# Two-layer hybrid block: three attention branches, gated mixing, residual output

A Trainium2 kernel in Tile, and a series of changes to it. Each change is traced through the code, then its result is given.

For each of two layers the kernel normalises 256 tokens, projects them with weights split into a high and a low float32r part, and runs attention branches a, b and c whose gated outputs are mixed and added to `xr`. `Stream` loads weight blocks ahead of use by DMA, TensorE multiplies and transposes into PSUM, and VectorE, ScalarE and GpSimd do the rest. `piece` runs one projection as a fill, then `lag.step()` runs one stage of every queued list in queue order, and then the first stage of a new task. Tiles with one tag share the slots of that tag, for example tag `t` with two PSUM banks and tag `big4` with one SBUF slot. Waits follow the order in which the code writes the accesses to a tile, so a read is ordered only behind writes that stand before it.

## The inputs

The reference program's inputs, by name, type and shape:

~~~text
x: float32 [1, 256, 1024]
positions: int32 [1, 256]
norm_g: float32 [2, 1024]
w_in: float32 [2, 1024, 6540]
q_norm_a: float32 [2, 64]
k_norm_a: float32 [2, 64]
q_norm_b: float32 [2, 64]
k_norm_b: float32 [2, 64]
q_norm_c: float32 [2, 64]
k_norm_c: float32 [2, 64]
cmp_pos: float32 [2, 32, 64]
cmp_k_w1: float32 [2, 2048, 128]
cmp_k_w2: float32 [2, 128, 64]
cmp_v_w1: float32 [2, 2048, 128]
cmp_v_w2: float32 [2, 128, 64]
w_br_a: float32 [2, 384, 1024]
w_br_b: float32 [2, 256, 1024]
w_br_c: float32 [2, 256, 1024]
w_out: float32 [2, 1024, 1024]
~~~

## The kernel

This version passes the check below.

~~~python
import math
from contextlib import ExitStack
import numpy as np
import concourse.bass as bass
import concourse.tile as tile
from concourse import mybir
from concourse._compat import with_exitstack
F32 = mybir.dt.float32
F32R = mybir.dt.float32r
I32 = mybir.dt.int32
AF = mybir.ActivationFunctionType
ALU = mybir.AluOpType
AX = mybir.AxisListType
PSUM = bass.MemoryType.PSUM
P = 128
S = 256
D = 1024
L = 2
KT = D // P
HD = 64
EPS = 1e-6
BIG = 1e30
NCMP = 15
QA, KA, VA, ZA = 0, 384, 768, 1152
QB, KCB, VCB, GB, ZB = 1536, 1792, 1856, 2176, 2188
QC, KC, VC, ZC = 2444, 2700, 2956, 3212
GATE = 3468
C_ID, C_MC, C_MA, C_MX, C_RV, C_END = 0, 128, 512, 896, 928, 930
F_FR, F_PI, F_END = 0, 16, 16 + 16 * 5
def const_array():
    c = np.zeros((P, C_END), np.float32)
    p = np.arange(P)[:, None]
    c[:, C_ID:C_MC] = np.eye(P, dtype=np.float32)
    for off, q0, nk in ((0, 0, 128), (128, 128, 256)):
        d = q0 + p - np.arange(nk)[None]
        c[:, C_MC + off:C_MC + off + nk] = np.where(d >= 0, 0.0, BIG)
        m = ((d >= 0) & (d <= 128)).astype(int) + ((d >= 0) & (d % 4 == 0)) + ((d >= 0) & (d % 16 == 0))
        c[:, C_MA + off:C_MA + off + nk] = np.where(m > 0, -np.log(np.maximum(m, 1)), BIG)
    j = np.arange(16)[None]
    for t in range(2):
        ok = (16 * j + 31 <= t * 128 + p) & (j < NCMP)
        c[:, C_MX + 16 * t:C_MX + 16 * t + 16] = np.where(ok, 0.0, BIG)
        c[:, C_RV + t:C_RV + t + 1] = (t * 128 + p >= 31) * 0.5
    return c
def freq_array():
    f = np.float32(500000.0) ** (-np.arange(8, dtype=np.float32) / np.float32(8))
    c = np.zeros((P, F_END), np.float32)
    c[:, :F_PI] = np.tile(f, 2)[None]
    c[:, F_PI:] = np.repeat(np.array(inv_two_pi_parts(), np.float32), 16)[None]
    return c
WO = ((0, 3), (3, 6), (6, 8))
def weight_blocks():
    out = []
    for l in range(L):
        def cols(key, *rs):
            for h in range(2):
                out.append(((key, l, h), [('w_in', l, 4 * h, 4 * h + 4, rs)]))
        cols("b0", (QB, QB + 320))
        cols("b1", (VCB + 64, VCB + 128), (VCB + 192, VCB + 256), (VCB + 128, VCB + 192),
             (VCB + 256, VCB + 320), (VCB, VCB + 64), (GB, GB + 12))
        cols("zb", (ZB, ZB + 256))
        for i in range(3):
            cols(f"a{i}", (QA + 384 * i, QA + 384 * i + 384))
        for i in range(2):
            cols(f"c{i}", (QC + 384 * i, QC + 384 * i + 384))
        cols("za", (ZA, ZA + 384))
        cols("zc", (ZC, ZC + 256))
        for i in range(8):
            cols(f"g{i}", (GATE + 256 * i, GATE + 256 * i + 256))
        for i in range(4):
            c0 = GATE + 2 * D + 256 * i
            cols(f"gc{i}", (c0, c0 + 256))
            r = ((256 * i, 256 * i + 256),)
            out.append((("bra", l, i), [('w_br_a', l, 0, 3, r)]))
            out.append((("brbc", l, i), [('w_br_b', l, 0, 2, r), ('w_br_c', l, 0, 2, r)]))
        for h in range(2):
            for i, (k0, k1) in enumerate(WO):
                out.append((("wo", l, h, i), [('w_out', l, k0, k1, ((512 * h, 512 * h + 512),))]))
    return out
def block_shape(b):
    return sum(p[3] - p[2] for p in b[1]), sum(r[1] - r[0] for r in b[1][0][4])
NPART = 5
def inv_two_pi_parts():
    from fractions import Fraction
    x = Fraction(10 ** 69, 6283185307179586476925286766559005768394338798750211641949889184615632)
    out = []
    for _ in range(NPART):
        q = Fraction(2) ** (math.floor(math.log2(float(x))) - 11)
        v = (x // q) * q
        out.append(float(v))
        x -= v
    return out
@with_exitstack
def hybrid_kernel(ctx, tc, x, norm_g, pos, rowsin, gbin, cmp_k_w1, cmp_k_w2, cmp_v_w1, cmp_v_w2, wst, cst, frq, out):
    nc = tc.nc
    V, A, G, T = nc.vector, nc.scalar, nc.gpsimd, nc.tensor
    cp = ctx.enter_context(tc.tile_pool(name="cp", bufs=1))
    wp = ctx.enter_context(tc.tile_pool(name="wp", bufs=1))
    sp = ctx.enter_context(tc.tile_pool(name="sp", bufs=2))
    ps_mm = ctx.enter_context(tc.tile_pool(name="ps_mm", bufs=3, space=PSUM))
    ps_s = ctx.enter_context(tc.tile_pool(name="ps_s", bufs=2, space=PSUM))
    ps_t = ctx.enter_context(tc.tile_pool(name="ps_t", bufs=2, space=PSUM))
    ps_o = ctx.enter_context(tc.tile_pool(name="ps_o", bufs=1, space=PSUM))
    def mmps(name):
        return ps_mm.tile([P, 512], F32, tag="mm", name=name)
    def tps(name):
        return ps_t.tile([P, 512], F32, tag="t", name=name)
    xr = cp.tile([P, 2, D], F32, name="xr")
    cs = cp.tile([P, C_END], F32, name="cs")
    rows = cp.tile([44, P], F32, name="rows")
    posi = cp.tile([P, 2], I32, name="posi")
    gbc = cp.tile([P, 6, L, 16], F32, name="gbc")
    xv = x.rearrange("b (t p) d -> p (b t) d", p=P)
    nc.sync.dma_start(out=xr[:, 0, :], in_=xv[:, 0, :])
    fq = cp.tile([P, F_END], F32, name="fq")
    nc.scalar.dma_start(out=posi, in_=pos)
    nc.scalar.dma_start(out=fq, in_=frq)
    nc.scalar.dma_start(out=cs, in_=cst)
    nc.scalar.dma_start(out=rows, in_=rowsin)
    nc.scalar.dma_start(out=gbc.rearrange("p a b c -> p (a b c)"), in_=gbin.partition_broadcast(P))
    GQ = {"a": 0, "b": 1, "c": 2}
    GK = {"a": 3, "b": 4, "c": 5}
    ngb = {}
    def load_ngb(l):
        ngb[l] = sp.tile([P, D], F32, tag="big4", bufs=1, name=f"ngb{l}")
        nc.sync.dma_start(out=ngb[l], in_=norm_g[l].partition_broadcast(P))
    ident = cs[:, C_ID:C_ID + P]
    class Stream:
        def __init__(self, ahead):
            self.items, self.done, self.out, self.ahead = weight_blocks(), 0, {}, ahead
            self.pos = {b[0]: i for i, b in enumerate(self.items)}
            self.off, o = [], 0
            for b in self.items:
                kt, n = block_shape(b)
                self.off.append(o)
                o += P * kt * n
        def emit(self, i):
            key = self.items[i][0]
            kt, n = block_shape(self.items[i])
            m, o = kt * n, self.off[i]
            nm = "_".join(str(z) for z in key)
            raw = wp.tile([P, 1536], F32, tag="raw", bufs=3, name="raw_" + nm)
            nc.sync.dma_start(out=raw[:, :m], in_=wst[o:o + P * m].rearrange("(p m) -> p m", p=P))
            hi = wp.tile([P, 1536], F32R, tag="hi", bufs=5, name="hi_" + nm)
            lo = wp.tile([P, 1536], F32R, tag="lo", bufs=5, name="lo_" + nm)
            A.activation(hi[:, :m], raw[:, :m], AF.Copy)
            V.tensor_tensor(lo[:, :m], raw[:, :m], hi[:, :m].bitcast(F32), ALU.subtract)
            self.out[key] = (hi[:, :m].rearrange("p (k n) -> p k n", k=kt),
                             lo[:, :m].rearrange("p (k n) -> p k n", k=kt))
        def get(self, key):
            self.upto(self.pos[key] + 1 + self.ahead)
            return self.out[key]
        def upto(self, want):
            while self.done < min(want, len(self.items)):
                self.emit(self.done)
                self.done += 1
    ws = Stream(2)
    tb = cp.tile([P, 2, 16], F32, name="tb")
    ts = cp.tile([P, 2, 16], F32, name="ts")
    ctab = cp.tile([P, 6, L, 2, 16], F32, name="ctab")
    stab = cp.tile([P, 6, L, 2, 16], F32, name="stab")
    def rope_tables():
        posf = sp.tile([P, 2], F32, tag="rp_p", bufs=1, name="posf")
        V.tensor_copy(posf, posi)
        def tmp(name, w=16, dt=F32):
            return sp.tile([P, w], dt, tag="rp_" + name, bufs=1, name="rp_" + name)
        ang = tmp("ang")
        V.tensor_tensor(ang.rearrange("p (t j) -> p t j", t=2),
                        fq[:, F_FR:F_FR + 16].rearrange("p (t j) -> p t j", t=2),
                        posf.unsqueeze(2).broadcast_to([P, 2, 8]), ALU.mult)
        ah = tmp("ah", dt=F32R)
        V.tensor_copy(ah, ang)
        al = tmp("al")
        V.tensor_tensor(al, ang, ah.bitcast(F32), ALU.subtract)
        n = NPART * 16
        pr, rd = [sp.tile([P, 2 * S], F32, tag="f2", bufs=3, name="rp_" + z)[:, :2 * n] for z in ("pr", "rd")]
        parts = fq[:, F_PI:F_END].rearrange("p (i j) -> p i j", i=NPART)
        for o, a in ((0, ah.bitcast(F32)), (n, al)):
            V.tensor_tensor(pr[:, o:o + n].rearrange("p (i j) -> p i j", i=NPART),
                            a.unsqueeze(1).broadcast_to([P, NPART, 16]), parts, ALU.mult)
        magic = 1.5 * 2.0 ** 23
        def minus_fraction(x, y):
            V.tensor_scalar(y, x, magic, None, ALU.add)
            V.scalar_tensor_tensor(x, y, magic, x, ALU.subtract, ALU.subtract)
        minus_fraction(pr, rd)
        minus_fraction(pr, rd)
        tu = tmp("tu", 32)
        V.tensor_reduce(tu[:, 0:16], pr.rearrange("p (i j) -> p j i", j=16), AX.X, ALU.add)
        V.tensor_scalar(tu[:, 16:32], tu[:, 0:16], 0.25, None, ALU.add)
        r2 = tmp("r2", 32)
        minus_fraction(tu, r2)
        minus_fraction(tu, r2)
        lim = 3.1415925
        V.tensor_scalar(tu, tu, 2 * math.pi, lim, ALU.mult, ALU.min)
        V.tensor_scalar(tu, tu, -lim, None, ALU.max)
        for o, dst in ((0, ts), (16, tb)):
            A.activation(dst[:, :, 8:16], tu[:, o:o + 16].rearrange("p (t j) -> p t j", t=2), AF.Sin)
        V.tensor_copy(tb[:, :, 0:8], tb[:, :, 8:16])
        V.tensor_scalar(ts[:, :, 0:8], ts[:, :, 8:16], -1.0, None, ALU.mult)
        gl = gbc.rearrange("p i l d -> p (i l) d")
        cv = ctab.rearrange("p i l t d -> p (i l) t d")
        sv = stab.rearrange("p i l t d -> p (i l) t d")
        n = 6 * L
        def mul(dst, tab, g, w):
            V.tensor_tensor(dst, tab.unsqueeze(1).broadcast_to([P, n, 2, w]),
                            g.unsqueeze(2).broadcast_to([P, n, 2, w]), ALU.mult)
        mul(cv, tb, gl, 16)
        mul(sv[:, :, :, 0:8], ts[:, :, 0:8], gl[:, :, 8:16], 8)
        mul(sv[:, :, :, 8:16], ts[:, :, 8:16], gl[:, :, 0:8], 8)
    gcol = cp.tile([P, 44], F32, name="gcol")
    def gain_columns():
        for r in range(2):
            G.memset(rows[0:12, r * HD:r * HD + 16], 1.0)
        pt = tps("pt_rows")
        T.transpose(pt[:, :44], rows, ident[:44, :44])
        V.tensor_scalar(gcol[:, 0:6], pt[:, 0:6], -0.125, None, ALU.mult)
        V.tensor_copy(gcol[:, 6:44], pt[:, 6:44])
    def gvec(i, l):
        return gcol[:, 2 * i + l:2 * i + l + 1]
    halfneg = cp.tile([P, 16], F32, name="halfneg")
    G.memset(halfneg, -0.5)
    warm = cp.tile([P, 1], F32, name="warm")
    A.activation(warm, halfneg[:, 0:1], AF.Tanh)
    def rstd(dst, ss, n, width):
        V.tensor_scalar(dst, ss, 1.0 / width, EPS, ALU.mult, ALU.add)
        G.tensor_tensor(dst, dst, halfneg[:, :n], ALU.pow)
    xh = cp.tile([P, KT, S], F32R, name="xh")
    xl = cp.tile([P, KT, S], F32R, name="xl")
    def norm_x(l, t):
        nm = f"{l}_{t}"
        ss = sp.tile([P, 2], F32, tag="nx_ss", name="nss" + nm)
        for h in range(2):
            junk = sp.tile([P, 512], F32, tag="xn", bufs=3, name=f"junk{nm}_{h}")
            A.activation(junk, xr[:, t, h * 512:(h + 1) * 512], AF.Square, accum_out=ss[:, h:h + 1])
        r = sp.tile([P, 1], F32, tag="nx_r", name="nr" + nm)
        V.tensor_tensor(r, ss[:, 0:1], ss[:, 1:2], ALU.add)
        rstd(r, r, 1, D)
        for h in range(2):
            xn = sp.tile([P, 512], F32, tag="xn", bufs=3, name=f"xn{nm}_{h}")
            sl = slice(h * 512, (h + 1) * 512)
            V.scalar_tensor_tensor(xn, xr[:, t, sl], r, ngb[l][:, sl], ALU.mult, ALU.mult)
            pt = tps(f"ptx{nm}_{h}")
            for j in range(4):
                T.transpose(pt[:, j * P:(j + 1) * P], xn[:, j * P:(j + 1) * P], ident)
            pv = pt.rearrange("p (k n) -> p k n", k=4)
            dh = xh[:, 4 * h:4 * h + 4, t * P:(t + 1) * P]
            A.activation(dh, pv, AF.Copy)
            V.tensor_tensor(xl[:, 4 * h:4 * h + 4, t * P:(t + 1) * P], pv, dh.bitcast(F32), ALU.subtract)
    def proj_tok(l, key, n, t):
        pt = mmps(f"pj_{key}_{l}_{t}")
        for h in range(2):
            wh, wl = ws.get((key, l, h))
            for j in range(4):
                k = 4 * h + j
                a, b = xh[:, k, t * P:(t + 1) * P], xl[:, k, t * P:(t + 1) * P]
                T.matmul(pt[:, :n], a, wh[:, j], start=(k == 0), stop=False)
                T.matmul(pt[:, :n], a, wl[:, j], start=False, stop=False)
                T.matmul(pt[:, :n], b, wh[:, j], start=False, stop=(k == KT - 1))
        return pt
    def proj_feat(l, key, f0, nf, nm):
        pt = mmps(nm)
        w = [ws.get((key, l, h)) for h in range(2)]
        for f in range(nf):
            fs = slice((f0 + f) * P, (f0 + f + 1) * P)
            o = pt[:, f * S:(f + 1) * S]
            for k in range(KT):
                wh, wl = w[k // 4]
                T.matmul(o, wh[:, k % 4, fs], xh[:, k], start=(k == 0), stop=False)
                T.matmul(o, wh[:, k % 4, fs], xl[:, k], start=False, stop=False)
                T.matmul(o, wl[:, k % 4, fs], xh[:, k], start=False, stop=(k == KT - 1))
        return pt[:, :nf * S]
    def norm_rope(l, t, ps, segs, nm):
        n = sum(s[1] for s in segs)
        sq = sp.tile([P, 384], F32, tag="xn", bufs=3, name="sq" + nm)
        A.activation(sq[:, :n * HD], ps, AF.Square)
        r = sp.tile([P, 6], F32, tag="qr", name="qr" + nm)
        V.tensor_reduce(r[:, :n], sq[:, :n * HD].rearrange("p (h d) -> p h d", d=HD), AX.X, ALU.add)
        rstd(r[:, :n], r[:, :n], n, HD)
        qn = sp.tile([P, 6, HD], F32, tag="qn", bufs=3, name="qn" + nm)
        V.tensor_tensor(qn[:, :n], ps.rearrange("p (h d) -> p h d", d=HD),
                        r[:, :n].unsqueeze(2).broadcast_to([P, n, HD]), ALU.mult)
        ra = sp.tile([P, 6, 16], F32, tag="ra", bufs=1, name="ra" + nm)
        rb = sp.tile([P, 6, 16], F32, tag="rb", name="rb" + nm)
        for h0, hn, gi in segs:
            hs = slice(h0, h0 + hn)
            G.tensor_tensor(ra[:, hs], qn[:, hs, 0:16],
                            ctab[:, gi, l, t].unsqueeze(1).broadcast_to([P, hn, 16]), ALU.mult)
            for o in (0, 8):
                G.tensor_tensor(rb[:, hs, o:o + 8], qn[:, hs, 8 - o:16 - o],
                                stab[:, gi, l, t, o:o + 8].unsqueeze(1).broadcast_to([P, hn, 8]), ALU.mult)
        G.tensor_tensor(qn[:, :n, 0:16], ra[:, :n], rb[:, :n], ALU.add)
        return qn
    def unit(nm, qT, kT, vv, mask, po, prow, gate=None, first=True, last=True):
        sls = (slice(0, 128), slice(128, 384))
        hold = {}
        def scores():
            st = ps_s.tile([P, 512], F32, tag="s", name="s_" + nm)
            T.matmul(st[:, 0:128], qT[:, 0:128], kT[:, 0:128], start=True, stop=True)
            T.matmul(st[:, 128:384], qT[:, 128:256], kT, start=True, stop=True)
            m = sp.tile([P, 2], F32, tag="m", bufs=4, name="m_" + nm)
            den = sp.tile([P, 2], F32, tag="den", bufs=4, name="den_" + nm)
            pe = sp.tile([P, 384], F32, tag="pe", bufs=3, name="pe_" + nm)
            for t, sl in enumerate(sls):
                V.tensor_tensor_reduce(pe[:, sl], st[:, sl], mask[:, sl], 1.0, 3e38, ALU.add, ALU.min, m[:, t:t + 1])
            for t, sl in enumerate(sls):
                A.activation(pe[:, sl], pe[:, sl], AF.Exp, bias=m[:, t:t + 1], scale=-1.0, accum_out=den[:, t:t + 1])
            r = sp.tile([P, 2], F32, tag="r", bufs=4, name="r_" + nm)
            V.reciprocal(r, den)
            if gate is not None:
                V.tensor_tensor(r, r, gate, ALU.mult)
            for t, sl in enumerate(sls):
                V.tensor_scalar(pe[:, sl], pe[:, sl], r[:, t:t + 1], None, ALU.mult)
            hold["pe"] = pe
        def turn():
            pe = hold["pe"]
            pt = tps("pt_" + nm)
            for i in range(3):
                T.transpose(pt[:, i * P:(i + 1) * P], pe[:, i * P:(i + 1) * P], ident)
            pT = sp.tile([P, 384], F32, tag="pT", bufs=2, name="pT_" + nm)
            A.activation(pT, pt[:, :384], AF.Copy)
            hold["pT"] = pT
        def values():
            pT = hold["pT"]
            o = po()
            T.matmul(o[prow:prow + 64, 0:256], vv(0), pT[:, 0:256], start=first, stop=False)
            T.matmul(o[prow:prow + 64, 128:256], vv(1), pT[:, 256:384], start=False, stop=last)
        return [scores, turn, values]
    class Lag:
        def __init__(self):
            self.q = []
        def add(self, stages):
            self.q.append(list(stages))
        def step(self):
            for st in self.q:
                st.pop(0)()
            self.q = [st for st in self.q if st]
    mC, mA = cs[:, C_MC:C_MC + 384], cs[:, C_MA:C_MA + 384]
    for l in range(L):
        LN = f"l{l}"
        load_ngb(l)
        if l == 0:
            ws.upto(1)
            rope_tables()
        norm_x(l, 0)
        if l == 0:
            nc.sync.dma_start(out=xr[:, 1, :], in_=xv[:, 1, :])
        w1t = sp.tile([P, 2, 16, P], F32, tag="gt", bufs=1, name="w1" + LN)
        w2t = sp.tile([P, 2, HD], F32, tag="w2", bufs=1, name="w2" + LN)
        qTb = sp.tile([HD, 4, S], F32, tag="qTb", bufs=1, name="qTb" + LN)
        kTb = sp.tile([HD, 2, S], F32, tag="kTb", bufs=1, name="kTb" + LN)
        kc2 = sp.tile([P, 2, P], F32, tag="kc2", bufs=1, name="kc2" + LN)
        vb = sp.tile([P, 2, 2, HD], F32, tag="vb", bufs=1, name="vb" + LN)
        gs = sp.tile([P, 2, 3, 4], F32, tag="gs", bufs=1, name="gs" + LN)
        kct = sp.tile([HD, 16], F32, tag="kct", bufs=1, name="kct" + LN)
        vct = sp.tile([NCMP, HD], F32, tag="vct", bufs=1, name="vct" + LN)
        silz = sp.tile([P, 7, S], F32, tag="silz", bufs=1, name="silz" + LN)
        ogt = [sp.tile([P, 2, n, S], F32R, tag=tg, bufs=1, name=f"og{n}{tg}{LN}")
               for n, tg in ((3, "oga"), (2, "ogb"))]
        where = [(0, 0), (0, 1), (0, 2), (1, 0), (1, 1), (2, 0), (2, 1)]
        def b0(t):
            pj = proj_tok(l, "b0", 320, t)
            qn = norm_rope(l, t, pj[:, :320], ((0, 4, GQ["b"]), (4, 1, GK["b"])), f"b0{LN}{t}")
            G.tensor_copy(qn[:, 5], qn[:, 4])
            def post():
                pt = tps(f"ptkc{LN}{t}")
                T.transpose(pt[:, 0:P], qn[:, 4:6], ident)
                pv = pt[:, 0:P].rearrange("p (m r) -> p m r", r=2)
                for r in range(2):
                    rs = slice(r * HD, (r + 1) * HD)
                    V.tensor_scalar(kc2[rs, 0, t * HD:(t + 1) * HD], pv[rs, :, r], gvec(GK["b"], l)[rs], None, ALU.mult)
                pt = tps(f"ptqb{LN}{t}")
                for h in range(4):
                    T.transpose(pt[:HD, h * P:(h + 1) * P], qn[:, h], ident)
                V.tensor_scalar(qTb[:, :, t * P:(t + 1) * P], pt[:HD].rearrange("p (h n) -> p h n", h=4),
                                gvec(GQ["b"], l)[:HD], None, ALU.mult)
            return post
        def b1(t):
            pj = proj_tok(l, "b1", 332, t)
            qn = norm_rope(l, t, pj[:, :128], ((0, 2, GK["b"]),), f"b1{LN}{t}")
            A.activation(vb[:, t].rearrange("p i d -> p (i d)"), pj[:, 128:256], AF.Copy)
            vcd = sp.tile([P, 2, HD], F32, tag="vcd", bufs=2, name=f"vcd{LN}{t}")
            for i in range(2):
                A.activation(vcd[:, i], pj[:, 256:320], AF.Copy)
            A.activation(gs[:, t].rearrange("p k h -> p (k h)"), pj[:, 320:332], AF.Tanh, scale=0.5)
            def post():
                pt = tps(f"ptkb{LN}{t}")
                T.transpose(pt[:, 256:384], vcd.rearrange("p h d -> p (h d)"), ident)
                for i in range(2):
                    T.transpose(pt[:HD, i * P:(i + 1) * P], qn[:, i], ident)
                pv = pt[:, 256:384].rearrange("p (m r) -> p m r", r=2)
                for r in range(2):
                    rs = slice(r * HD, (r + 1) * HD)
                    V.tensor_copy(kc2[rs, 1, t * HD:(t + 1) * HD], pv[rs, :, r])
                V.tensor_scalar(kTb[:, :, t * P:(t + 1) * P], pt[:HD, 0:256].rearrange("p (h n) -> p h n", h=2),
                                gvec(GK["b"], l)[:HD], None, ALU.mult)
                if t == 1:
                    V.tensor_scalar(gs, gs, 1.0, None, ALU.add)
                    V.tensor_scalar(gs[:, :, 1:3], gs[:, :, 1:3], 0.5, None, ALU.mult)
            return post
        def compress(i):
            hold = {}
            def blocks():
                bl = sp.tile([P, 16, 16], F32, tag="bl", bufs=2, name=f"bl{i}{LN}")
                src = kc2[:, i].rearrange("p (c j) -> p j c", j=8)
                pc = gcol[:, 12 + 16 * l:28 + 16 * l]
                for hf in range(2):
                    V.tensor_tensor(bl[:, 8 * hf:8 * hf + 8, 0:NCMP], src[:, :, hf:hf + NCMP],
                                    pc[:, 8 * hf:8 * hf + 8].unsqueeze(2).broadcast_to([P, 8, NCMP]), ALU.add)
                hold["bl"] = bl
            def hidden():
                bl = hold["bl"]
                ph = tps(f"ph{i}{LN}")
                for j in range(16):
                    T.matmul(ph[:, 0:NCMP], w1t[:, i, j], bl[:, j, 0:NCMP], start=(j == 0), stop=(j == 15))
                th = sp.tile([P, 16], F32, tag="cth", name=f"cth{i}{LN}")
                A.activation(th[:, :NCMP], ph[:, 0:NCMP], AF.Tanh, scale=0.5)
                hh = sp.tile([P, 16], F32, tag="chh", name=f"chh{i}{LN}")
                V.scalar_tensor_tensor(hh[:, :NCMP], th[:, :NCMP], 1.0, ph[:, 0:NCMP], ALU.add, ALU.mult)
                hold["hh"] = hh
            def result():
                hh = hold["hh"]
                p2 = tps(f"p2{i}{LN}")
                if i == 0:
                    T.matmul(p2[:HD, 0:NCMP], w2t[:, i], hh[:, :NCMP], start=True, stop=True)
                    V.tensor_scalar(kct[:, :NCMP], p2[:HD, 0:NCMP], 0.5, None, ALU.mult)
                else:
                    T.matmul(p2[:NCMP, 0:HD], hh[:, :NCMP], w2t[:, i], start=True, stop=True)
                    V.tensor_scalar(vct, p2[:NCMP, 0:HD], 0.5, None, ALU.mult)
            return [blocks, hidden, result]
        pcT = sp.tile([NCMP, 4, S], F32, tag="big4", bufs=1, name="pcT" + LN)
        def compressed():
            hold = {}
            def scores():
                sc = ps_s.tile([P, 512], F32, tag="s", name="sc" + LN)
                for t in range(2):
                    for h in range(4):
                        o = (t * 4 + h) * 16
                        T.matmul(sc[:, o:o + NCMP], qTb[:, h, t * P:(t + 1) * P], kct[:, :NCMP], start=True, stop=True)
                s1 = sp.tile([P, 2, 4, NCMP], F32, tag="s1", bufs=1, name="s1" + LN)
                scv = sc[:, 0:128].rearrange("p (t h c) -> p t h c", t=2, h=4)
                for t in range(2):
                    mk = cs[:, C_MX + 16 * t:C_MX + 16 * t + NCMP].unsqueeze(1).broadcast_to([P, 4, NCMP])
                    V.tensor_tensor(s1[:, t], scv[:, t, :, 0:NCMP], mk, ALU.add)
                m1 = sp.tile([P, 2, 4], F32, tag="m1", name="m1" + LN)
                m1b = m1.unsqueeze(3).broadcast_to([P, 2, 4, NCMP])
                V.tensor_reduce(m1, s1, AX.X, ALU.min)
                V.tensor_tensor(s1, s1, m1b, ALU.subtract)
                A.activation(s1, s1, AF.Exp, scale=-1.0)
                V.tensor_reduce(m1, s1, AX.X, ALU.add)
                V.reciprocal(m1, m1)
                V.tensor_tensor(m1, m1, gs[:, :, 0], ALU.mult)
                V.tensor_tensor(m1, m1, cs[:, C_RV:C_RV + 2].unsqueeze(2).broadcast_to([P, 2, 4]), ALU.mult)
                V.tensor_tensor(s1, s1, m1b, ALU.mult)
                hold["s1"] = s1
            def turn(t):
                s1 = hold["s1"]
                pt = tps(f"ptc{LN}{t}")
                for h in range(4):
                    T.transpose(pt[:NCMP, h * P:(h + 1) * P], s1[:, t, h], ident)
                A.activation(pcT[:, :, t * P:(t + 1) * P], pt[:NCMP].rearrange("p (h n) -> p h n", h=4), AF.Copy)
            return [scores, lambda: turn(0), lambda: turn(1)]
        def qk_branch(br, nh, tag, size):
            np_ = nh // 2
            al = sp.tile([P, size], F32, tag=tag, bufs=1, name=f"qkv{br}{LN}")
            n = np_ * S
            qT, kT = [al[:, i * n:(i + 1) * n].rearrange("p (a s) -> p a s", s=S) for i in range(2)]
            vt = al[:, 2 * n:3 * n].rearrange("p (t c) -> p t c", t=2)
            kinds = [("q", h) for h in range(nh)] + [("k", h) for h in range(nh)]
            def block(b, t):
                heads = kinds[6 * b:6 * b + 6]
                nv = 6 - len(heads)
                pj = proj_tok(l, f"{br}{b}", 384, t)
                ts_ = slice(t * P, (t + 1) * P)
                if nv:
                    v0 = (6 * b + len(heads) - 2 * nh) * HD
                    A.activation(vt[:, t, v0:v0 + nv * HD], pj[:, len(heads) * HD:384], AF.Copy)
                if not heads:
                    return None
                segs = []
                for ty, gi in (("q", GQ[br]), ("k", GK[br])):
                    ix = [i for i, z in enumerate(heads) if z[0] == ty]
                    if ix:
                        segs.append((ix[0], len(ix), gi))
                qn = norm_rope(l, t, pj[:, :len(heads) * HD], segs, f"{br}{b}{LN}{t}")
                def post():
                    pt = tps(f"ptq{br}{b}{LN}{t}")
                    for i in range(len(heads) // 2):
                        T.transpose(pt[:, i * P:(i + 1) * P], qn[:, 2 * i:2 * i + 2], ident)
                    for h0, hn, gi in segs:
                        ty, hh_ = heads[h0]
                        dst = (qT if ty == "q" else kT)[:, hh_ // 2:(hh_ + hn) // 2, ts_]
                        V.tensor_scalar(dst, pt[:, h0 * HD:(h0 + hn) * HD].rearrange("p (h n) -> p h n", n=P),
                                        gvec(gi, l), None, ALU.mult)
                return post
            return (qT, kT, vt), [(lambda b=b, t=t: block(b, t)) for b in range(3 * nh // 6) for t in range(2)]
        def z_feat(key, f, nf, i):
            pz = proj_feat(l, key, f, nf, f"pz{key}{f}{LN}")
            tz = sp.tile([P, 2 * S], F32, tag="f2", bufs=3, name=f"tz{key}{f}{LN}")
            A.activation(tz[:, :nf * S], pz, AF.Tanh, scale=0.5)
            V.scalar_tensor_tensor(silz[:, i:i + nf].rearrange("p f s -> p (f s)"), tz[:, :nf * S], 1.0, pz,
                                   ALU.add, ALU.mult)
        def gate_feat(key, slot):
            pg = proj_feat(l, key, 0, 2, f"pg{key}{LN}")
            A.activation(gt[:, slot:slot + 2].rearrange("p f s -> p (f s)"), pg, AF.Tanh, scale=0.5)
        def finish(po, i):
            og = sp.tile([P, 2 * S], F32, tag="f2", bufs=3, name=f"og{i}{LN}")[:, :S]
            V.tensor_tensor(og, po[:, 0:S], silz[:, i], ALU.mult)
            b, k = where[i]
            A.activation(ogt[b][:, 0, k], og, AF.Copy)
            V.tensor_tensor(ogt[b][:, 1, k], og, ogt[b][:, 0, k].bitcast(F32), ALU.subtract)
        def pair_out(nm):
            hold = []
            def get():
                if not hold:
                    hold.append(ps_o.tile([P, 512], F32, tag="o", name=nm))
                return hold[0]
            return get
        def attn_b():
            out_ = []
            for pr in range(2):
                po = pair_out(f"pob{pr}{LN}")
                for hp in range(2):
                    h = 2 * pr + hp
                    for i in (1, 0):
                        st = unit(f"b{h}{i}{LN}", qTb[:, h], kTb[:, i], lambda kt, i=i: vb[:, kt, i], mC,
                                  po, hp * HD, gate=gs[:, :, 1 + i, h], first=(i == 1), last=False)
                        if i == 0:
                            def end(f=st[2], h=h, hp=hp, po=po, pr=pr):
                                f()
                                T.matmul(po()[hp * HD:hp * HD + HD, 0:S], vct, pcT[:, h], start=False, stop=True)
                                if hp == 1:
                                    finish(po(), 3 + pr)
                            st[2] = end
                        out_.append(st)
            return out_
        def attn(br, qkv, nh, mask, f0):
            qT, kT, vt = qkv
            out_ = []
            for pr in range(nh // 2):
                po = pair_out(f"po{br}{pr}{LN}")
                for hp in range(2):
                    h = 2 * pr + hp
                    rs = slice(hp * HD, hp * HD + HD)
                    st = unit(f"{br}{h}{LN}", qT[rs, pr], kT[rs, pr],
                              lambda kt, h=h: vt[:, kt, h * HD:(h + 1) * HD], mask, po, hp * HD)
                    if hp == 1:
                        def end(f=st[2], po=po, pr=pr):
                            f()
                            finish(po(), f0 + pr)
                        st[2] = end
                    out_.append(st)
            return out_
        lag = Lag()
        def piece(fill, task=None):
            post = fill()
            lag.step()
            if post is not None:
                lag.add([post])
            if task is not None:
                task[0]()
                if task[1:]:
                    lag.add(task[1:])
        if l == 0:
            gain_columns()
        piece(lambda: b0(0))
        piece(lambda: b1(0))
        norm_x(l, 1)
        for i, (w1, w2) in enumerate(((cmp_k_w1, cmp_k_w2), (cmp_v_w1, cmp_v_w2))):
            nc.sync.dma_start(out=w1t[:, i], in_=w1[l].rearrange("(j p) h -> p j h", p=P))
            nc.sync.dma_start(out=w2t[:, i], in_=w2[l])
        piece(lambda: b0(1))
        piece(lambda: b1(1))
        piece(lambda: z_feat("zb", 0, 2, 3))
        qkv_a, blocks_a = qk_branch("a", 6, "yh", 2304)
        qkv_c, blocks_c = qk_branch("c", 4, "yl", 2048)
        fills = blocks_a + blocks_c
        tasks = [compress(0), compress(1)] + attn_b()
        piece(fills[0], tasks[0])
        piece(fills[1], tasks[1])
        piece(fills[2], tasks[2])
        lag.add(compressed())
        piece(fills[3], tasks[3])
        for f, t in zip(fills[4:], tasks[4:]):
            piece(f, t)
        tasks = attn("a", qkv_a, 6, mA, 0) + attn("c", qkv_c, 4, mC, 5)
        fills = [lambda: z_feat("za", 0, 2, 0), lambda: z_feat("za", 2, 1, 2), lambda: z_feat("zc", 0, 2, 5)]
        fills += [lambda i=i: gate_feat(f"g{i}", 2 * i) for i in range(8)]
        piece(fills[0], tasks[0])
        piece(fills[1], tasks[1])
        gt = sp.tile([P, 20, S], F32, tag="gt", bufs=1, name="gt" + LN)
        ogt.append(sp.tile([P, 2, 2, S], F32R, tag="qTb", bufs=1, name=f"ogc{LN}"))
        for f, t in zip(fills[2:], tasks[2:] + [None]):
            piece(f, t)
        yh = yl = None
        for p in range(4):
            piece(lambda p=p: gate_feat(f"gc{p}", 16 + 2 * (p % 2)))
            if yh is None:
                while lag.q:
                    lag.step()
                yh = sp.tile([P, KT, S], F32R, tag="yh", bufs=1, name="yh" + LN)
                yl = sp.tile([P, KT, S], F32R, tag="yl", bufs=1, name="yl" + LN)
            wa, wbc = ws.get(("bra", l, p)), ws.get(("brbc", l, p))
            yt = None
            for bi, (w, k0, nk, g0) in enumerate(((wa, 0, 3, 2 * p), (wbc, 0, 2, 8 + 2 * p),
                                                  (wbc, 2, 2, 16 + 2 * (p % 2)))):
                wh, wl = w
                pu = mmps(f"pu{bi}{p}{LN}")
                for f in range(2):
                    fs = slice(f * P, (f + 1) * P)
                    o = pu[:, f * S:(f + 1) * S]
                    for k in range(nk):
                        gh, gl = ogt[bi][:, 0, k], ogt[bi][:, 1, k]
                        T.matmul(o, wh[:, k0 + k, fs], gh, start=(k == 0), stop=False)
                        T.matmul(o, wh[:, k0 + k, fs], gl, start=False, stop=False)
                        T.matmul(o, wl[:, k0 + k, fs], gh, start=False, stop=(k == nk - 1))
                ut = sp.tile([P, 2 * S], F32, tag="f2", bufs=3, name=f"ut{bi}{p}{LN}")
                V.scalar_tensor_tensor(ut, gt[:, g0:g0 + 2].rearrange("p f s -> p (f s)"), 1.0, pu, ALU.add, ALU.mult)
                if yt is not None:
                    V.tensor_tensor(ut, ut, yt, ALU.add)
                yt = ut
            y2 = yh[:, 2 * p:2 * p + 2].rearrange("p f s -> p (f s)")
            A.activation(y2, yt, AF.Copy, scale=0.25)
            V.scalar_tensor_tensor(yl[:, 2 * p:2 * p + 2].rearrange("p f s -> p (f s)"), yt, 0.25, y2.bitcast(F32),
                                   ALU.mult, ALU.subtract)
        for h in range(2):
            for t in range(2):
                pw = mmps(f"pw{h}{t}{LN}")
                ts_ = slice(t * P, (t + 1) * P)
                for i, (k0, k1) in enumerate(WO):
                    wh, wl = ws.get(("wo", l, h, i))
                    for k in range(k0, k1):
                        T.matmul(pw, yh[:, k, ts_], wh[:, k - k0], start=(k == 0), stop=False)
                        T.matmul(pw, yh[:, k, ts_], wl[:, k - k0], start=False, stop=False)
                        T.matmul(pw, yl[:, k, ts_], wh[:, k - k0], start=False, stop=(k == KT - 1))
                xs = xr[:, t, h * 512:(h + 1) * 512]
                V.tensor_tensor(xs, pw, xs, ALU.add)
                if l == L - 1:
                    nc.sync.dma_start(out=out.rearrange("b (t p) d -> p (b t) d", p=P)[:, t, h * 512:(h + 1) * 512],
                                      in_=xs)
def kernel(**inputs):
    import concourse.bacc as _bacc
    from concourse.bass_utils import run_bass_kernel_spmd as _run
    a = {k: np.asarray(v) for k, v in inputs.items()}
    gains = np.stack([a[k] for k in ('q_norm_a', 'q_norm_b', 'q_norm_c', 'k_norm_a', 'k_norm_b', 'k_norm_c')])
    parts = []
    for key, pieces in weight_blocks():
        blk = []
        for name, l, k0, k1, ranges in pieces:
            w = a[name][l].reshape(-1, P, a[name].shape[2])[k0:k1]
            blk.append(np.concatenate([w[:, :, c0:c1] for c0, c1 in ranges], axis=2))
        parts.append(np.ascontiguousarray(np.concatenate(blk).transpose(1, 0, 2)).reshape(-1))
    ins = {
        'x': a['x'],
        'norm_g': a['norm_g'],
        'pos': a['positions'].reshape(2, P).T,
        'rows': np.concatenate([np.concatenate([gains, gains], axis=2).reshape(12, P),
                                a['cmp_pos'].reshape(L * 16, P)]),
        'gb': gains[:, :, :16].reshape(-1),
        'ck1': a['cmp_k_w1'], 'ck2': a['cmp_k_w2'], 'cv1': a['cmp_v_w1'], 'cv2': a['cmp_v_w2'],
        'wst': np.concatenate(parts),
        'cst': const_array(),
        'frq': freq_array(),
    }
    nc = _bacc.Bacc("TRN2", target_bir_lowering=False, num_devices=1)
    arrays, args = {}, []
    for name, v in ins.items():
        v = np.ascontiguousarray(v)
        arrays[f"in_{name}"] = v
        args.append(nc.dram_tensor(f"in_{name}", v.shape, mybir.dt.from_np(v.dtype), kind="ExternalInput").ap())
    args.append(nc.dram_tensor("out_0", (1, S, D), F32, kind="ExternalOutput").ap())
    with tile.TileContext(nc, schedule_with_timeline_sim=True) as tc:
        hybrid_kernel(tc, *args)
    r = _run(nc, [arrays], core_ids=[0])
    return r.results[0]["out_0"]
~~~

## The check

Each version is built for the chip and then run in the instruction-level simulator with its race detector on. The run must end, and the outputs must be finite and agree with the reference within bounds. A version can fail by a data race (a PSUM bank conflict among them), a semaphore race, a deadlock, NaN or inf, wrong values, a read of memory that it has not written, or a refusal by the build. The simulator fills memory that was never written with NaN and refuses most reads of bytes that still belong to an earlier tile. Tile gives a tile its slot at its first write; tiles of one tag take their slots in the order in which the code first writes them, while other ready work may be reordered; a deadlock over slots is found when the kernel is built.

## Change 1, to the kernel above

~~~diff
--- before.py
+++ after.py
@@ -565,6 +565,8 @@
         piece(lambda: b0(0))
         piece(lambda: b1(0))
         norm_x(l, 1)
+        if l == 0:
+            gain_columns()
         for i, (w1, w2) in enumerate(((cmp_k_w1, cmp_k_w2), (cmp_v_w1, cmp_v_w2))):
             nc.sync.dma_start(out=w1t[:, i], in_=w1[l].rearrange("(j p) h -> p j h", p=P))
             nc.sync.dma_start(out=w2t[:, i], in_=w2[l])
@@ -578,8 +580,9 @@
         piece(fills[0], tasks[0])
         piece(fills[1], tasks[1])
         piece(fills[2], tasks[2])
-        lag.add(compressed())
+        cmp_ = compressed()
         piece(fills[3], tasks[3])
+        lag.add(cmp_)
         for f, t in zip(fills[4:], tasks[4:]):
             piece(f, t)
         tasks = attn("a", qkv_a, 6, mA, 0) + attn("c", qkv_c, 4, mC, 5)
~~~

The change adds a second `gain_columns()` call after `norm_x(l, 1)` in layer 0, and queues the stages of `compressed()` after `piece(fills[3], tasks[3])` instead of before it. Two things are to be checked: whether a repeated run of `gain_columns` leaves `rows` and `gcol` with the same values, and whether both `turn` stages write `pcT` before the first `end` in `attn_b` reads it.

`gain_columns` sets `rows[0:12, r * HD:r * HD + 16]` to 1.0 for two values of `r`, transposes `rows` into `pt`, and writes all 44 columns of `gcol` from `pt`. A second run sets the same elements to the same constant, and the factor -0.125 is applied to `pt`, not to `gcol`. Both tiles end with the same values.

`tasks[2]` is the unit h = 0, i = 1, and `tasks[3]` is h = 0, i = 0, whose third stage is `end`. `piece(fills[3], tasks[3])` runs its `scores` and queues its `turn` and `end`. Only then does `lag.add(cmp_)` queue `scores`, `turn(0)` and `turn(1)` behind them.

The step of `fills[4]` runs the unit's `turn`, then the compressed `scores`. The step of `fills[5]` walks the queue in order: `end` comes first and `turn(0)` after it. `end` therefore issues the matmul on `pcT[:, h]` before any write of `pcT`. Tag `big4` has `bufs=1`, and its bytes were filled as `ngb[0]` by `load_ngb(l)`, so the matmul reads bytes of that earlier tile.

Verdict: it reads memory that it has not written, or goes out of bounds.

Result: the version read memory that it had not written, or went out of bounds.

~~~text
RuntimeError: Attempt to read data for sbuf tensor pcTl0_180 (id: 51) accessed memory that's potentially conflicting with
  - ngb0_99 (line 125, id: 21)
~~~

## Change 2, to the kernel above

~~~diff
--- before.py
+++ after.py
@@ -560,11 +560,11 @@
                 task[0]()
                 if task[1:]:
                     lag.add(task[1:])
-        if l == 0:
-            gain_columns()
         piece(lambda: b0(0))
         piece(lambda: b1(0))
         norm_x(l, 1)
+        if l == 0:
+            gain_columns()
         for i, (w1, w2) in enumerate(((cmp_k_w1, cmp_k_w2), (cmp_v_w1, cmp_v_w2))):
             nc.sync.dma_start(out=w1t[:, i], in_=w1[l].rearrange("(j p) h -> p j h", p=P))
             nc.sync.dma_start(out=w2t[:, i], in_=w2[l])
@@ -578,8 +578,9 @@
         piece(fills[0], tasks[0])
         piece(fills[1], tasks[1])
         piece(fills[2], tasks[2])
-        lag.add(compressed())
+        cmp_ = compressed()
         piece(fills[3], tasks[3])
+        lag.add(cmp_)
         for f, t in zip(fills[4:], tasks[4:]):
             piece(f, t)
         tasks = attn("a", qkv_a, 6, mA, 0) + attn("c", qkv_c, 4, mC, 5)
~~~

The change moves `gain_columns()` from before `piece(lambda: b0(0))` to after `norm_x(l, 1)`, and queues the stages of `compressed()` after `piece(fills[3], tasks[3])`. Two things are to be checked: whether `gcol` is written before the first `post` that `lag.step()` runs reads it through `gvec`, and whether `pcT` is fully written before the first `end` in `attn_b` reads it.

`piece(lambda: b0(0))` runs the fill, steps an empty queue, and queues the `post` of `b0(0)`. `piece(lambda: b1(0))` runs its fill, and then its `lag.step()` pops that `post`. This `post` scales `kc2` by `gvec(GK["b"], l)`, which is column 2 * 4 + 0 = 8 of `gcol`, and `qTb` by `gvec(GQ["b"], l)`, column 2.

`gcol` is first written inside `gain_columns`, which now stands after both pieces and after `norm_x(l, 1)`. A read is ordered only behind writes that precede it in the code, so nothing holds these reads back; the later writes of `gcol` wait for them instead. `post` multiplies by memory that was never written.

`pcT` is a second fault. `end` of `tasks[3]` is queued ahead of the compressed stages, so at `fills[5]` it reads `pcT` before `turn(0)` writes it. That matmul follows `f()`, whose operand `pT` derives from `qTb`, and `qTb` comes from the same `post`. The read of `gcol` is met first.

Verdict: it reads memory that it has not written, or goes out of bounds.

Result: the version read memory that it had not written, or went out of bounds.

~~~text
RuntimeError: Attempt to read data for sbuf tensor gcol_92 (id: 16) accessed memory that's uninitialized
~~~

## Change 3, to the kernel above

~~~diff
--- before.py
+++ after.py
@@ -565,6 +565,8 @@
         piece(lambda: b0(0))
         piece(lambda: b1(0))
         norm_x(l, 1)
+        if l == 0:
+            gain_columns()
         for i, (w1, w2) in enumerate(((cmp_k_w1, cmp_k_w2), (cmp_v_w1, cmp_v_w2))):
             nc.sync.dma_start(out=w1t[:, i], in_=w1[l].rearrange("(j p) h -> p j h", p=P))
             nc.sync.dma_start(out=w2t[:, i], in_=w2[l])
~~~

The change adds a second call of `gain_columns()` in layer 0, after `norm_x(l, 1)`, and keeps the first call. Two things are to be checked: whether the repeated memset of `rows` and rewrite of `gcol` leave the same values for every `post` that reads `gvec`, and whether the extra `pt_rows` tile can take and release a slot of tag `t` in its place in the order.

The first call stands before `piece(lambda: b0(0))`, so `gcol` is written before the `post` of `b0(0)` reads it during `piece(lambda: b1(0))`. The second call sets `rows[0:12, 0:16]` and `rows[0:12, 64:80]` to 1.0, the values they already hold, and transposes the same `rows`. `gcol[:, 0:6]` is computed from `pt` times -0.125, so the factor is not applied twice. The rewrite waits for the earlier reads of `gcol`, and the posts of `b1(0)`, `b0(1)` and `b1(1)` follow it; each finds the same numbers.

Tag `t` has two slots of one bank each. Just before the new `pt_rows`, `norm_x(l, 1)` writes two `ptx` tiles, which are freed by the operations that write `xh` and `xl` from them. `pt_rows` then takes a slot, and the two VectorE operations into `gcol` free it. Those wait for the transpose and for the earlier accesses of `gcol`, in the first call and in the `post` already issued, none of which needs a later tile of tag `t`. The next tile, `ptkb`, gets a slot that these readers free, and the pools still total 3 + 2 + 2 + 1 = 8 banks.

Verdict: it passes the check.

Result: the version passed the check.
